# Expert weight streaming: grouped three-slab loads, identity slot order and separate readiness semaphores for the first, steady and last loads

A Trainium2 kernel in raw Bass, reviewed for correctness before it was run.

## The reference

~~~python
import math
import jax, jax.numpy as jnp
from jax import lax
import numpy as np
D_MODEL = 1024
BATCH = 1
SEQ = 256
DEPTH = 2
MEM_LEN = 256
EPS = 1e-6
SB_HEADS = 8
SB_HEAD_DIM = 64
SB_WIDTH = SB_HEADS * SB_HEAD_DIM
SB_BLOCK = 128
GLA_HEADS = 4
GLA_DK = 64
GLA_DV = 128
GLA_KW = GLA_HEADS * GLA_DK
GLA_VW = GLA_HEADS * GLA_DV
GLA_GATE_RANK = 16
GLA_GATE_TAU = 16.0
GLA_CHUNK = 64
CA_HEADS = 4
CA_HEAD_DIM = 128
CA_WIDTH = CA_HEADS * CA_HEAD_DIM
N_BRANCH = 3
IN_SPLITS = (SB_WIDTH, SB_WIDTH, SB_WIDTH, GLA_KW, GLA_KW, GLA_VW, GLA_GATE_RANK, GLA_VW, CA_WIDTH, N_BRANCH * D_MODEL)
IN_WIDTH = 3 * SB_WIDTH + 2 * GLA_KW + 2 * GLA_VW + GLA_GATE_RANK + CA_WIDTH + N_BRANCH * D_MODEL
D_FF = 2816
N_EXPERTS = 8
TOP_K = 2
D_FF_EXPERT = 3584
N_DENSE = (DEPTH + 1) // 2
N_MOE = DEPTH // 2
kernel_name = 'hybrid_sb_gla_memxattn_moe_trunk'
def rms_norm(x, g):
    xf = x.astype(jnp.float32)
    y = xf * lax.rsqrt(jnp.mean(xf * xf, axis=-1, keepdims=True) + EPS)
    return (y * g.astype(jnp.float32)).astype(x.dtype)
def split_heads(t, n):
    b, s, w = t.shape
    return t.reshape(b, s, n, w // n).transpose(0, 2, 1, 3)
def merge_heads(t):
    b, h, s, d = t.shape
    return t.transpose(0, 2, 1, 3).reshape(b, s, h * d)
def stick_breaking_attention(q, k, v):
    s_len, d = q.shape[2], q.shape[3]
    scale = d ** -0.5
    outs = []
    for i in range(s_len // SB_BLOCK):
        q0 = i * SB_BLOCK
        q1 = q0 + SB_BLOCK
        qb = q[:, :, q0:q1].astype(jnp.float32)
        kb = k[:, :, :q1].astype(jnp.float32)
        z = jnp.einsum('bhtd,bhsd->bhts', qb, kb) * scale
        causal = jnp.arange(q1)[None, :] < jnp.arange(q0, q1)[:, None]
        log_beta = jax.nn.log_sigmoid(z)
        log_1m_beta = jnp.where(causal, log_beta - z, 0.0)
        tail = lax.cumsum(log_1m_beta, axis=3, reverse=True) - log_1m_beta
        w = jnp.where(causal, jnp.exp(log_beta + tail), 0.0)
        outs.append(jnp.einsum('bhts,bhsd->bhtd', w.astype(v.dtype), v[:, :, :q1]))
    return jnp.concatenate(outs, axis=2)
def gla_chunked(q, k, v, log_a):
    b_, h_, s_len, dk = q.shape
    dv = v.shape[-1]
    c = GLA_CHUNK
    n = s_len // c
    qf = q.astype(jnp.float32).reshape(b_, h_, n, c, dk) * (dk ** -0.5)
    kf = k.astype(jnp.float32).reshape(b_, h_, n, c, dk)
    vf = v.astype(jnp.float32).reshape(b_, h_, n, c, dv)
    cum = jnp.cumsum(log_a.astype(jnp.float32).reshape(b_, h_, n, c, dk), axis=3)
    cum_last = cum[:, :, :, -1:, :]
    q_dec = qf * jnp.exp(cum)
    k_inv = kf * jnp.exp(-cum)
    k_end = kf * jnp.exp(cum_last - cum)
    tri = jnp.tril(jnp.ones((c, c), dtype=bool))
    scores = jnp.where(tri, jnp.einsum('bhnid,bhnjd->bhnij', q_dec, k_inv), 0.0)
    o_intra = jnp.einsum('bhnij,bhnjv->bhniv', scores, vf)
    kv_chunk = jnp.einsum('bhnjd,bhnjv->bhndv', k_end, vf)
    decay_chunk = jnp.exp(cum_last[:, :, :, 0, :])
    def step(state, inp):
        dec, kv = inp
        return dec[..., None] * state + kv, state
    _, states = lax.scan(step, jnp.zeros((b_, h_, dk, dv), jnp.float32),
                         (jnp.moveaxis(decay_chunk, 2, 0), jnp.moveaxis(kv_chunk, 2, 0)))
    states = jnp.moveaxis(states, 0, 2)
    o_inter = jnp.einsum('bhnid,bhndv->bhniv', q_dec, states)
    return (o_intra + o_inter).reshape(b_, h_, s_len, dv).astype(v.dtype)
def memory_cross_attention(q, mk, mv):
    d = q.shape[-1]
    s = jnp.einsum('bhtd,bhmd->bhtm', q.astype(jnp.float32), mk.astype(jnp.float32)) * (d ** -0.5)
    p = jax.nn.softmax(s, axis=-1)
    return jnp.einsum('bhtm,bhmd->bhtd', p.astype(mv.dtype), mv)
def hybrid_mixer(x, mem, norm_g, w_in, sb_q_g, sb_k_g, gla_a_up, gla_a_b, gla_o_g, ca_q_g, ca_k_g,
                 mem_norm_g, w_mem_kv, w_br_sb, w_br_gla, w_br_ca, w_out):
    b_, s_len, dm = x.shape
    h = rms_norm(x, norm_g)
    proj = h @ w_in
    offsets = np.cumsum(IN_SPLITS)[:-1].tolist()
    sb_q, sb_k, sb_v, g_q, g_k, g_v, g_a, g_r, ca_q, gates = jnp.split(proj, offsets, axis=-1)
    q_a = rms_norm(split_heads(sb_q, SB_HEADS), sb_q_g)
    k_a = rms_norm(split_heads(sb_k, SB_HEADS), sb_k_g)
    o_a = merge_heads(stick_breaking_attention(q_a, k_a, split_heads(sb_v, SB_HEADS)))
    log_a = jax.nn.log_sigmoid((g_a @ gla_a_up + gla_a_b).astype(jnp.float32)) / GLA_GATE_TAU
    o_b = gla_chunked(split_heads(g_q, GLA_HEADS), split_heads(g_k, GLA_HEADS),
                      split_heads(g_v, GLA_HEADS), split_heads(log_a, GLA_HEADS))
    o_b = merge_heads(rms_norm(o_b, gla_o_g)) * jax.nn.silu(g_r)
    mkv = rms_norm(mem, mem_norm_g) @ w_mem_kv
    m_k, m_v = jnp.split(mkv, 2, axis=-1)
    q_c = rms_norm(split_heads(ca_q, CA_HEADS), ca_q_g)
    k_c = rms_norm(split_heads(m_k, CA_HEADS), ca_k_g)
    o_c = merge_heads(memory_cross_attention(q_c, k_c, split_heads(m_v, CA_HEADS)))
    g = jax.nn.sigmoid(gates.astype(jnp.float32)).astype(x.dtype).reshape(b_, s_len, N_BRANCH, dm)
    merged = g[:, :, 0] * (o_a @ w_br_sb) + g[:, :, 1] * (o_b @ w_br_gla) + g[:, :, 2] * (o_c @ w_br_ca)
    return merged @ w_out
def swiglu(h, w_gate_up, w_down):
    gt, up = jnp.split(h @ w_gate_up, 2, axis=-1)
    return (jax.nn.silu(gt) * up) @ w_down
def moe_swiglu(h, w_router, w_gate_up, w_down):
    b_, s_len, dm = h.shape
    t = h.reshape(-1, dm)
    logits = (t @ w_router).astype(jnp.float32)
    top_val, top_idx = lax.top_k(logits, TOP_K)
    top_w = jax.nn.softmax(top_val, axis=-1)
    combine = jnp.sum(jax.nn.one_hot(top_idx, N_EXPERTS, dtype=jnp.float32) * top_w[..., None], axis=1)
    combine = combine.astype(t.dtype)
    y = jnp.zeros_like(t)
    for e in range(N_EXPERTS):
        y = y + combine[:, e:e + 1] * swiglu(t, w_gate_up[e], w_down[e])
    return y.reshape(b_, s_len, dm)
def setup_inputs(seed: int = 0) -> dict:
    key = jax.random.key(seed)
    ks = jax.random.split(key, 24)
    f32 = jnp.float32
    L = DEPTH
    def nrm(k, shape, fan_in):
        return jax.random.normal(k, shape, f32) * (fan_in ** -0.5)
    def gain(k, shape):
        return 1.0 + 0.1 * jax.random.normal(k, shape, f32)
    return {
        'x': jax.random.normal(ks[0], (BATCH, SEQ, D_MODEL), f32),
        'mem': jax.random.normal(ks[1], (BATCH, MEM_LEN, D_MODEL), f32),
        'mix_norm_g': gain(ks[2], (L, D_MODEL)),
        'w_in': nrm(ks[3], (L, D_MODEL, IN_WIDTH), D_MODEL),
        'sb_q_g': gain(ks[4], (L, SB_HEAD_DIM)),
        'sb_k_g': gain(ks[5], (L, SB_HEAD_DIM)),
        'gla_a_up': nrm(ks[6], (L, GLA_GATE_RANK, GLA_KW), GLA_GATE_RANK),
        'gla_a_b': 0.1 * jax.random.normal(ks[7], (L, GLA_KW), f32),
        'gla_o_g': gain(ks[8], (L, GLA_DV)),
        'ca_q_g': gain(ks[9], (L, CA_HEAD_DIM)),
        'ca_k_g': gain(ks[10], (L, CA_HEAD_DIM)),
        'mem_norm_g': gain(ks[11], (L, D_MODEL)),
        'w_mem_kv': nrm(ks[12], (L, D_MODEL, 2 * CA_WIDTH), D_MODEL),
        'w_br_sb': nrm(ks[13], (L, SB_WIDTH, D_MODEL), SB_WIDTH),
        'w_br_gla': nrm(ks[14], (L, GLA_VW, D_MODEL), GLA_VW),
        'w_br_ca': nrm(ks[15], (L, CA_WIDTH, D_MODEL), CA_WIDTH),
        'w_out': nrm(ks[16], (L, D_MODEL, D_MODEL), D_MODEL),
        'ffn_norm_g': gain(ks[17], (L, D_MODEL)),
        'ff_w_gate_up': nrm(ks[18], (N_DENSE, D_MODEL, 2 * D_FF), D_MODEL),
        'ff_w_down': nrm(ks[19], (N_DENSE, D_FF, D_MODEL), D_FF),
        'moe_w_router': nrm(ks[20], (N_MOE, D_MODEL, N_EXPERTS), D_MODEL),
        'moe_w_gate_up': nrm(ks[21], (N_MOE, N_EXPERTS, D_MODEL, 2 * D_FF_EXPERT), D_MODEL),
        'moe_w_down': nrm(ks[22], (N_MOE, N_EXPERTS, D_FF_EXPERT, D_MODEL), D_FF_EXPERT),
    }
def reference(x, mem, mix_norm_g, w_in, sb_q_g, sb_k_g, gla_a_up, gla_a_b, gla_o_g, ca_q_g, ca_k_g,
              mem_norm_g, w_mem_kv, w_br_sb, w_br_gla, w_br_ca, w_out, ffn_norm_g,
              ff_w_gate_up, ff_w_down, moe_w_router, moe_w_gate_up, moe_w_down):
    for layer in range(DEPTH):
        x = x + hybrid_mixer(x, mem, mix_norm_g[layer], w_in[layer], sb_q_g[layer], sb_k_g[layer],
                             gla_a_up[layer], gla_a_b[layer], gla_o_g[layer], ca_q_g[layer], ca_k_g[layer],
                             mem_norm_g[layer], w_mem_kv[layer], w_br_sb[layer], w_br_gla[layer],
                             w_br_ca[layer], w_out[layer])
        h = rms_norm(x, ffn_norm_g[layer])
        j = layer // 2
        if layer % 2 == 0:
            x = x + swiglu(h, ff_w_gate_up[j], ff_w_down[j])
        else:
            x = x + moe_swiglu(h, moe_w_router[j], moe_w_gate_up[j], moe_w_down[j])
    return x
_drawn_inputs = setup_inputs
def setup_inputs(seed=0):
    import zlib
    import numpy as np
    out = dict(_drawn_inputs(seed))
    spreads = {}
    factors = {'ca_q_g': 2.844}
    for name, (base, spread) in spreads.items():
        noise = np.random.default_rng([zlib.crc32(name.encode()), seed]).standard_normal(out[name].shape)
        drawn = base * np.exp(spread * noise) if base else spread * noise
        out[name] = __import__('jax').numpy.asarray(drawn.astype(out[name].dtype))
    for name, factor in factors.items():
        out[name] = (out[name] * factor).astype(out[name].dtype)
    return out
~~~

## The kernel before

This version passed the check below.

Parts that the change does not touch are left out, as marked.

~~~python
from contextlib import ExitStack
import concourse.bass as bass
from concourse import mybir
F32 = mybir.dt.float32
F32R = mybir.dt.float32r
I32 = mybir.dt.int32
U32 = mybir.dt.uint32
ALU = mybir.AluOpType
ACT = mybir.ActivationFunctionType
AX = mybir.AxisListType
P = 128
SEQ, DM, MEM = 256, 1024, 256
NT = SEQ // P
KT = DM // P
LAYERS = 2
EPS = 1e-6
BW = 512
SB_HEADS, SB_DH = 8, 64
GLA_HEADS, GLA_DK, GLA_DV, GLA_CHUNK, GATE_RANK, GATE_TAU = 4, 64, 128, 64, 16, 16.0
CA_HEADS, CA_DH = 4, 128
BRANCHES = 3
D_FF, EXPERTS, D_EXP = 2816, 8, 3584
C_SBQ, C_SBK, C_SBV, C_GQK, C_GV = 0, BW, 2 * BW, 3 * BW, 4 * BW
C_GA = C_GV + GLA_HEADS * GLA_DV
C_GR = C_GA + GATE_RANK
C_CAQ = C_GR + GLA_HEADS * GLA_DV
C_GATE = C_CAQ + CA_HEADS * CA_DH
SLAB = 1024
RAW, SPLIT = 5, 5
AHEAD = SPLIT - 1
CA_DELAY = 4
GROUP = 4
EXP_SLAB = 2048
EXP_RAW = 21
FF_BLOCKS = [(c, min(BW, D_FF - c)) for c in range(0, D_FF, BW)]
FF_PARTS = [FF_BLOCKS[:3], FF_BLOCKS[3:]]
FF_KT = 3 * BW // P
STEP = [(c, min(DM, D_EXP - c)) for c in range(0, D_EXP, DM)]
STEPS = len(STEP)
GU = [KT * 2 * w // EXP_SLAB for _, w in STEP]
DN = [w // P * DM // EXP_SLAB for _, w in STEP]
EXP_SLABS = sum(GU) + sum(DN)
HT = DM // P
LANE, LANES = 32, 4
OUT = DM // LANES
HT_END = STEP[-1][1] // P
assert EXP_SLABS % EXP_RAW == 0
def blocks_of(i):
    return BLOCKS_AT[i] if type(i) is int and i < len(BLOCKS_AT) else FEW_BLOCKS
def column(n):
    return slice(n, n + 1) if type(n) is int else bass.ds(n, 1)
def is_first(i):
    return type(i) is int and i == 0
WIDE_BLOCKS, FEW_BLOCKS = 3, 2
CAP, FEW = WIDE_BLOCKS * LANE, FEW_BLOCKS * LANE
BLOCKS_AT = (3, 2, 3, 2, 3, 3, 2)
FEW_SLOTS = EXPERTS - BLOCKS_AT.count(WIDE_BLOCKS)
RANK_OF_SLOT = (0, 1, 5, 2, 6, 7, 3, 4)
OVER = 6
SLOTS = EXPERTS + OVER
TURNS = 4
BIAS = 32
GAINS = 16 * LAYERS * 10
class Product:
    def __init__(self, name, layer, kind, lhs, slabs, width, banks, taker):
        self.name, self.layer, self.kind, self.lhs = name, layer, kind, lhs
        self.slabs, self.width, self.banks, self.taker = slabs, width, banks, taker
        n = len(slabs)
        if name.startswith("branch") or name == "out":
            sizes = [min(GROUP, n - i) for i in range(0, n, GROUP)]
        elif name == "ff_down":
            sizes = [GROUP] + [1] * (n - 2 * GROUP) + [GROUP]
        else:
# ... lines 74 to 78 left out
def product_table(w_in, w_mem_kv, w_br, w_out, ff_gu, ff_down):
    table = []
    def add(name, layer, kind, lhs, slabs, width, banks, taker):
        p = Product(name, layer, kind, lhs, slabs, width, banks, taker)
        p.first = sum(len(q.slabs) for q in table)
        p.end = p.first + len(slabs)
        p.before = [q for q in table if q.banks & banks][-3:]
        p.nth = sum(q.taker == taker for q in table) + 1
# ... lines 87 to 90 left out
    def cols(name, layer, w, c, width, lhs, taker, pair=None):
# ... lines 92 to 95 left out
        if width < 256:
            slabs = [v]
        else:
            n = SLAB // width
            slabs = [v[:, k:k + n, :] for k in range(0, KT, n)]
        add(name, layer, "cols", lhs, slabs, width, pairs[pair], taker)
    def rows(name, layer, w, r, n, lhs, banks):
        slabs = [w[r + P * k:r + P * (k + 1), :] for k in range(n)]
        add(name, layer, "rows", lhs, slabs, DM, banks, "rows")
    for l in range(LAYERS):
        cols("mem_k", l, w_mem_kv[l], 0, BW, "xt0", "act")
# ... lines 107 to 125 left out
def trunk(nc, x_in, mem_in, mix_norm_g, w_in, sb_q_g, sb_k_g, gla_a_up, gla_a_b, gla_o_g, ca_q_g,
          ca_k_g, mem_norm_g, w_mem_kv, w_br_sb, w_br_gla, w_br_ca, w_out, ffn_norm_g, ff_gate_up,
          ff_down, moe_router, moe_slabs, out):
    table = product_table(w_in, w_mem_kv, (w_br_sb, w_br_gla, w_br_ca), w_out, ff_gate_up[0],
                          ff_down[0])
    flat = [s for p in table for s in p.slabs]
    PRE = len(flat)
    tokens = x_in[0].rearrange("(t p) d -> p t d", p=P)
    memory_in = mem_in[0].rearrange("(t p) d -> p t d", p=P)
    result = out[0].rearrange("(t p) d -> p t d", p=P)
    with ExitStack() as ctx:
        def sb(name, shape, dt=F32):
            return ctx.enter_context(nc.sbuf_tensor(name, shape, dt))
        def sem(name):
            return ctx.enter_context(nc.semaphore(name))
# ... lines 141 to 154 left out
        token_no = sb("token_no", [P, NT, 2])
        slot_i = sb("slot_i", [1, 1 + EXPERTS + OVER], I32)
        topu = sb("topu", [P, NT, EXPERTS], U32)
        token_of = sb("token_of", [P, 1], I32)
        route_w = sb("route_w", [P, KT, EXPERTS])
        with ExitStack() as trunk_only:
            def early(name, shape, dt=F32):
                return trunk_only.enter_context(nc.sbuf_tensor(name, shape, dt))
# ... lines 163 to 176 left out
            w_hi = early("w_hi", [P, SPLIT, SLAB], F32R)
            w_lo = early("w_lo", [P, SPLIT, SLAB], F32R)
            gain = early("gain", [P, DM])
            r1 = early("r1", [P, 8192], F32R)
            hn = early("hn", [P, NT, DM])
            xt0 = early("xt0", [P, 2, KT, SEQ], F32R)
            tri = early("tri", [P, 2, P], F32R)
            a_up = early("a_up", [BIAS + 1, LAYERS, GLA_HEADS * GLA_DK])
        exp_raw = sb("exp_raw", [P, EXP_RAW, EXP_SLAB])
        with nc.sbuf_tensor("xg_tok", [P, DM], F32) as xg_tok:
            pass
        yf = sb("yf", [P, DM])
        hs = sb("hs", [P, DM])
        xf = sb("xf", [P, KT, CAP])
        hf = sb("hf", [P, 2, 2 * WIDE_BLOCKS, P])
        sel = sb("sel", [P, NT, P])
        selT = sb("selT", [P, WIDE_BLOCKS, SEQ])
        small = sb("small", [P, 1536])
        PLACES = (0, 1, 2, 3, 4, 20, 5, 6, 7, 17, 18, 9, 10, 11, 12, 13, 14, 15, 8, 16, 19)
        assert sorted(PLACES) == list(range(EXP_RAW))
        exp_slots = [exp_raw[:, n, :] for n in PLACES]
        route_x = exp_raw[:, 19, :].rearrange("p (t k c) -> p t k c", t=NT, k=KT)
        xt1 = r1[:, 0:4096].rearrange("p (s k t) -> p s k t", s=2, k=KT)
        ot = [r1[:, 4096 + 2048 * i:6144 + 2048 * i].rearrange("p (s k t) -> p s k t", s=2, k=4)
              for i in range(2)]
        ht = r1[:, 0:2 * FF_KT * SEQ].rearrange("p (s k t) -> p s k t", s=2, k=FF_KT)
        sb_parts = r1[:, 6144:6144 + 2 * 768].rearrange("p (s h n) -> p s h n", s=2, h=2)
        def view(a, *dims):
            n = 1
            for d in dims:
                n *= d
            v = scr[:, a:a + n]
            names = "abc"[:len(dims)]
            if len(dims) == 1:
                return v
            return v.rearrange(f"p ({' '.join(names)}) -> p {' '.join(names)}",
                               **{k: d for k, d in zip(names[1:], dims[1:])})
        sb_u, sb_w, sb_e = view(0, 2, 384), view(768, 2, 384), view(1536, 2, 384)
        la, lg = view(0, NT, 256), view(512, NT, 256)
# ... lines 216 to 231 left out
        E = EXPERTS
# ... lines 233 to 247 left out
        pa = ctx.enter_context(nc.psum_tensor("pa", [P, 4 * BW], F32))
        ps = ctx.enter_context(nc.psum_tensor("ps", [P, 4 * BW], F32))
        raw_ready = [sem(f"raw_ready{i}") for i in range(RAW)]
        hi_ready, lo_ready, slab_used = sem("hi_ready"), sem("lo_ready"), sem("slab_used")
        taken = {"act": sem("act_took"), "dve": sem("dve_took"), "rows": sem("tile_took")}
        tile_done, left_done = sem("tile_done"), sem("left_done")
        side_ready, side_free = sem("side_ready"), sem("side_free")
        first_tile = [sem("mem_tile0_loaded"), sem("mem_tile1_loaded")]
        mem_reloaded, first_gain = sem("mem_reloaded"), sem("first_gain")
        x_loaded, gain_loaded, gains_loaded = (sem(n) for n in (
            "x_loaded", "gain_loaded", "gains_loaded"))
        consts = sem("consts")
        norm_sq, norm_ms, norm_rs, norm_done = (sem(f"norm_{n}") for n in ("sq", "ms", "rs", "done"))
        turn_ready, turn_hi, turn_lo = sem("turn_ready"), sem("turn_hi"), sem("turn_lo")
        head_ms, head_rs, head_scaled, head_done = (sem(f"head_{n}") for n in (
            "ms", "rs", "scaled", "done"))
        sb_sp, sb_uu, sb_um, sb_min, sb_exp, sb_wm, sb_hi, sb_tri, sb_u_hi, sb_u_lo = (
            sem(f"sb_{n}") for n in ("softplus", "u", "u_masked", "arg", "weight", "weight_masked",
                                     "hi", "tri", "u_hi", "u_lo"))
        gla_lg, gla_la, gla_exp, gla_dec, gla_sc, gla_zero, gla_mask, gla_state, \
            gla_o, gla_scaled, gla_hi = (sem(f"gla_{n}") for n in (
                "lg", "la", "exp", "dec", "scores", "zero", "masked", "states", "o",
                "scaled", "hi"))
        ca_max, ca_exp, ca_scaled, ca_pt, ca_ptv, ca_hi = (sem(f"ca_{n}") for n in (
            "max", "exp", "scaled", "pT_act", "pT_dve", "hi"))
        branch_lo = sem("branch_lo")
        merge_step = sem("merge_step")
        ff_h, ff_hi, ff_lo = (sem(f"ff_{n}") for n in ("h", "hi", "lo"))
        act_step, dve_step, pool_step = sem("act_step"), sem("dve_step"), sem("pool_step")
        r_const, r_assign, r_gap, r_wd, r_table = (sem(f"route_{n}") for n in (
            "consts", "assigned", "gap", "weights", "table"))
        route_loaded, route_h, route_turned, route_act, route_dve, route_logit, route_pos, \
            route_count = (sem(f"route_{n}") for n in (
                "w_loaded", "h", "turned", "x_act", "x_dve", "logits", "positions", "counts"))
        h_stored = sem("h_stored")
        sel_ready, token_found, token_ready, token_seen, token_loaded = (sem(n) for n in (
            "sel_ready", "token_found", "token_ready", "token_seen", "token_loaded"))
        gathered, x_act, x_dve, selt_turned, selt_ready = (sem(n) for n in (
            "gathered", "x_act", "x_dve", "selt_turned", "selt_ready"))
        e_silu, e_h, e_turned, e_act, e_dve, y_ready, scattered, added = (sem(n) for n in (
            "e_silu", "e_h", "e_turned", "e_act", "e_dve", "y_ready", "scattered", "added"))
        stored, tail_scattered = sem("stored"), sem("tail_scattered")
        more_ready = [sem(f"more_ready{i}") for i in range(EXP_RAW)]
        def slab_ready(i, j):
            return i * (16 * EXP_SLABS // EXP_RAW) + 16 * (j // EXP_RAW + 1)
        def lanes_wide(s):
            return STEP[s][1] // LANES
        def hidden_tiles(s):
            return lanes_wide(s) // P
        def turned_hidden(s):
            dst = ps[:, DM:2 * DM] if s < STEPS - 1 else pa[:, 3 * BW:4 * BW]
            return dst.rearrange("p (m c) -> p m c", c=P)
        def gate_up(s, h, blocks):
            w = lanes_wide(s)
            return pa[:, 0:blocks * BW].rearrange("p (b c) -> p b c", c=BW)[:, :, h * w:(h + 1) * w]
        def hidden_rows(s, blocks):
            w = lanes_wide(s)
            return hs[:, 0:blocks * w].rearrange("p (b c) -> p b c", c=w)
        def dve_number(i, s):
            wide = sum(b == WIDE_BLOCKS for b in BLOCKS_AT[:i])
            return wide * (STEPS - 1) + s + 1
        def lane(a, g):
            return a[g * LANE:(g + 1) * LANE]
# ... lines 311 to 316 left out
        h_rows = nc.dram_tensor("h_rows", [SEQ, DM], F32)
        sizes = []
        for p in table:
            for s in p.slabs:
                sizes.append(KT * p.width if p.width < 256 else SLAB)
        block = ctx.enter_context(nc.Block())
        def in_order(side_work, product, alone):
            waiting = []
            def side():
                while waiting:
                    try:
                        next(waiting[0][1])
                        return
                    except StopIteration:
                        waiting.pop(0)
            def finish(name=None):
                while waiting and (name is None or any(n == name for n, _ in waiting)):
                    side()
            alone["start"]()
            for p in table:
                if p.name == "mem_k":
                    finish()
                    alone["x_norm"](p.layer)
                    waiting.insert(0, ("x_turn", alone["x_turn"](p.layer)))
                elif p.name == "sb_q":
                    finish("x_turn")
                elif p.name in ("branch0", "branch1", "branch2"):
                    finish({"branch0": "sb", "branch1": "gla", "branch2": "ca"}[p.name])
                elif after_norm(p):
                    finish()
                    alone["ffn_tokens"](p.layer)
                elif p is last_down:
                    waiting.append(("memory", alone["memory"](p.layer + 1)))
                product(p, side, finish)
# ... lines 351 to 358 left out
        NORMED = ("mem_k", "sb_q", "sb_k", "ca_q")
        def split_slabs(p, splits_until, side, take, edge):
            for g, group in enumerate(p.groups):
                s = p.first + group[0] + 1 + AHEAD
                splits_until(s)
                if g not in p.by_tile:
                    side()
                    continue
                if g == 0:
                    edge("first")
                side()
                side()
# ... lines 371 to 379 left out
                side()
                if final and not first_out(p):
                    edge("tile1")
                side()
                if p.kind == "rows" and final and not first_out(p):
                    take(1)
                splits_until(s + 3)
# ... lines 387 to 395 left out
        LEFT, RIGHT = slice(0, BW), slice(BW, DM)
        LEFT_K, RIGHT_K = slice(0, KT // 2), slice(KT // 2, KT)
# ... lines 398 to 409 left out
        def head_dim(p):
            return SB_DH if p.name in ("sb_q", "sb_k") else CA_DH
        def hidden_before(p):
            return sum(len(FF_PARTS[i]) for i in range([q for q in table if q.name == "ff_down"]
                                                       .index(p)))
        def hidden_tile(p):
            c = [q for q in table if q.name == "ff_up"].index(p)
            part = [x for x in FF_PARTS if FF_BLOCKS[c] in x][0]
            return (FF_BLOCKS[c][0] - part[0][0]) // P
        @block.sync
        def _(sp):
            sp.dma_start(hn[:, 0, :], memory_in[:, 0, :]).then_inc(first_tile[0], 16)
            sp.dma_start(gain[:, :], mem_norm_g[0].rearrange("(o d) -> o d", o=1)
                         .broadcast_to([P, DM])).then_inc(first_gain, 16)
            sp.dma_start(hn[:, 1, :], memory_in[:, 1, :]).then_inc(first_tile[1], 16)
            EARLY = {20: 1, 16: 1, 15: 1, 13: 1, 12: 1, 10: 1, 4: 1, 3: 1, 2: 1, 1: 2}
            branch1 = [p for p in table if p.name == "branch1"][-1]
            last_gate = [p for p in table if p.name == "gate1"][-1]
            def expert_slabs(e, i):
                for j in range(EXP_SLABS):
                    if not is_first(i) or j >= EXP_RAW:
                        sp.wait_ge(slab_used, i * EXP_SLABS + (PRE + j - EXP_RAW + 1))
                    elif j == 0:
                        sp.wait_ge(branch_lo, BRANCHES + 1)
                    elif j == 1:
                        sp.wait_ge(branch_lo, BRANCHES + 2)
                    elif j == 4:
                        sp.wait_ge(ca_max, LAYERS)
                    elif j == 5:
                        sp.wait_ge(slab_used, branch1.end)
                    elif j == 6:
                        sp.wait_ge(branch_lo, BRANCHES + 3)
                    elif j == 9:
                        sp.wait_ge(slab_used, last_gate.end)
                    elif j == 11:
                        sp.wait_ge(lo_ready, PRE)
                    elif j == 13:
                        sp.wait_ge(slab_used, PRE)
                    elif j == 18:
                        sp.wait_ge(norm_done, NT * 3 * LAYERS)
                    elif j == 20:
                        sp.wait_ge(route_logit, NT)
                    sp.dma_start(exp_slots[j % EXP_RAW], moe_slabs[bass.ds(e, 1), j]
                                 .rearrange("e p n -> (e p) n"))\
                        .then_inc(more_ready[j % EXP_RAW], 16)
                    yield
            first_slabs = expert_slabs(0, 0)
            for s, src in enumerate(flat):
                if s == 2:
                    sp.dma_start(xs[:, :, :], tokens).then_inc(x_loaded, 16)
                if s == 8 * RAW:
                    sp.dma_start(route_w[:, :, :], moe_router[0].rearrange("(k p) n -> p k n", p=P))\
                        .then_inc(route_loaded, 16)
                if s >= RAW:
                    sp.wait_ge(lo_ready, s - RAW + 1)
                dst = raw_slot(s)[:, 0:sizes[s]]
                if len(src.shape) == 3:
                    dst = dst.rearrange("p (k n) -> p k n", k=src.shape[1])
                sp.dma_start(dst, src).then_inc(raw_ready[s % RAW], 16)
                for _ in range(EARLY.get(PRE - s, 0)):
                    next(first_slabs)
            for _ in first_slabs:
                pass
            sp.wait_ge(r_table, 1)
            slots = sp.value_load(slot_i[0:1, 0:1], min_val=EXPERTS, max_val=SLOTS)
            with sp.Fori(1, slots) as i:
                e = sp.value_load(slot_i[0:1, bass.ds(i + 1, 1)], min_val=0, max_val=EXPERTS - 1)
                for _ in expert_slabs(e, i):
                    pass
            for t in range(NT):
                sp.wait_ge(added, slots * NT + (t + 1))
                sp.dma_start(result[:, t, :], xs[:, t, :]).then_inc(stored, 16)
            sp.wait_ge(stored, NT * 16)
        @block.gpsimd
        def _(pool):
            steps = 0
            def link(ins):
                nonlocal steps
                steps += 1
                ins.then_inc(pool_step, 1)
                pool.wait_ge(pool_step, steps)
            gain_order = [g[l] for l in range(LAYERS) for g in (mem_norm_g, mix_norm_g, ffn_norm_g)]
            def load_gain(k):
                pool.wait_ge(norm_done, NT * k)
                pool.dma_start(gain[:, :], gain_order[k].rearrange("(o d) -> o d", o=1)
                               .broadcast_to([P, DM])).then_inc(gain_loaded, 16)
            def start():
# ... lines 497 to 561 left out
            def product(p, side, finish):
                for _ in p.slabs:
                    side()
                if p.name in NORMED:
# ... lines 566 to 663 left out
            def fetch_tokens(i):
                pool.wait_ge(token_ready, i + 1)
                pool.sem_inc(token_seen, 1)
                pool.indirect_dma_start(
                    out=xg_tok[:, :], out_offset=None, in_=h_rows[:, :],
                    in_offset=bass.IndirectOffsetOnAxis(ap=token_of[:, 0:1], axis=0),
                    bounds_check=SEQ - 1, oob_is_err=False).then_inc(token_loaded, 16)
            fetch_tokens(0)
            pool.wait_ge(r_table, 1)
            slots = pool.value_load(slot_i[0:1, 0:1], min_val=EXPERTS, max_val=SLOTS)
            with pool.Fori(1, slots) as i:
                fetch_tokens(i)
        @block.scalar
        def _(act):
# ... lines 678 to 683 left out
            def split(s):
                act.wait_ge(raw_ready[s % RAW], 16 * (s // RAW + 1))
                if s >= SPLIT:
                    act.wait_ge(slab_used, s - SPLIT + 1)
                n = sizes[s]
                dst, raw = w_hi[:, s % SPLIT, 0:n], raw_slot(s)[:, 0:n]
# ... lines 690 to 693 left out
            def splits_until(n):
                nonlocal done
                while done < min(n, PRE):
                    split(done)
                    done += 1
# ... lines 699 to 753 left out
            def edge(p, at):
                if (p.name, at) == ("branch2", "tile1"):
                    turned(xt0, ps, 0)
                elif (p.name, at) == ("out", "first") or (p is first_gate and at == "first"):
                    turned(xt0, ps, 1)
                elif (p.name, at) == ("out", "tile0"):
                    act.wait_ge(taken["rows"], residual("out", p.layer, 0))
                    square(xs, 0)
                elif first_out(p) and at == "tile1":
                    turned(xt0, ps, 0)
                elif last_out(p) and at == "tile1":
                    route_left(0, 1)
                    act.preload_act_table_set("exp_and_others")
# ... lines 767 to 772 left out
            def product(p, side, finish):
# ... lines 774 to 777 left out
                if p.taker != "act":
                    return
                act.wait_ge(slab_used, p.end)
                l = p.layer
                first_memory = l == 0 and p.name in ("mem_k", "mem_v")
# ... lines 783 to 958 left out
            def output(n, blocks):
                act.wait_ge(slab_used, n * EXP_SLABS + PRE)
                act.activation(yf[:, 0:blocks * OUT], ps[:, 0:blocks * OUT], ACT.Copy)\
                    .then_inc(y_ready, 1)
            def expert(i, blocks, blocks_ago, blocks_next):
# ... lines 964 to 971 left out
                for s in range(STEPS):
# ... lines 973 to 980 left out
                    used += GU[s]
                    act.wait_ge(slab_used, used)
                    act.activation(hidden_rows(s, blocks), gate_up(s, 0, blocks), ACT.Silu)\
                        .then_inc(e_silu, 1)
# ... lines 985 to 996 left out
        def _(dve):
# ... lines 998 to 1004 left out
            def splits_until(n):
                nonlocal done
                while done < min(n, PRE):
# ... lines 1008 to 1014 left out
                    dve.tensor_tensor(dst, raw, hi.bitcast(F32), ALU.subtract)\
                        .then_inc(lo_ready, 1)
                    done += 1
            visits = 0
# ... lines 1019 to 1120 left out
            def take(p, t):
# ... lines 1122 to 1125 left out
                elif not last_out(p):
                    dve.wait_ge(slab_used, p.end)
                count = NT * (p.nth - 1) + t + 1
                if last_out(p) and t == NT - 1:
# ... lines 1130 to 1134 left out
                    route_scale(0, 1)
                    dve.wait_ge(slab_used, p.end)
                    dve.tensor_tensor(xs[:, t, RIGHT], pa[:, t * DM + BW:(t + 1) * DM],
                                      xs[:, t, RIGHT], ALU.add).then_inc(taken["rows"], 1)
# ... lines 1139 to 1167 left out
            def product(p, side, finish):
# ... lines 1169 to 1173 left out
                if p.taker != "dve":
                    return
                dve.wait_ge(slab_used, p.end)
                if p.name == "ff_up":
                    b = min(p.banks)
# ... lines 1179 to 1504 left out
            def expert(i, blocks, blocks_next):
# ... lines 1506 to 1510 left out
                for s in range(STEPS):
# ... lines 1512 to 1519 left out
                    used += GU[s]
                    dve.wait_ge(slab_used, used)
                    dve.wait_ge(e_silu, i * STEPS + (s + 1))
                    dve.tensor_tensor(hidden_rows(s, blocks), gate_up(s, 1, blocks),
# ... lines 1524 to 1544 left out
        def _(pe):
# ... lines 1546 to 1552 left out
            norms = turns = ffs = 0
            def turn_tokens(normed, banks, t, first=False):
                nonlocal norms, turns
                if banks is ps and t == 0:
# ... lines 1557 to 1619 left out
            def merged_turn(l, t):
                pe.wait_ge(merge_step, NT * (BRANCHES * (l + 1) - 1) + t + 1)
                turn_tokens(False, ps, t)
            def passes(dst, hi, lo, m_hi, m_lo, first, last):
                pe.matmul(dst, hi, m_hi, start=first, stop=False)
                pe.matmul(dst, hi, m_lo, start=False, stop=False)
                return pe.matmul(dst, lo, m_hi, start=False, stop=last)
            def product(p, side, finish):
# ... lines 1628 to 1647 left out
                def multiply(n, tiles):
                    s = p.first + n
                    pe.wait_ge(lo_ready, s + 1)
                    if p.width < P:
                        for k in range(KT):
# ... lines 1653 to 1674 left out
                def multiply_halves(group, t):
                    for c in range(2):
                        for i, n in enumerate(group):
# ... lines 1678 to 1683 left out
                            if c == 1:
                                ins.then_inc(slab_used, 1)
                            if (c, i) == (1, 1):
                                route_turn(1, (0, KT // 2), 2 * NT + 3)
# ... lines 1688 to 1690 left out
                for g, group in enumerate(p.groups):
                    if g not in p.by_tile:
                        if g == 0:
                            ready(range(NT))
                        multiply(group[0], range(NT)).then_inc(slab_used, 1)
                        side()
                        continue
                    for t in range(NT):
# ... lines 1699 to 1705 left out
                        for i, n in enumerate(group):
                            ins = multiply(n, [t])
                            last = n == group[-1]
                            if t == NT - 1:
                                ins.then_inc(slab_used, 1)
                            elif last and p.kind == "rows" and g == len(p.groups) - 1:
                                ins.then_inc(tile_done, 1)
                            if i in ((1, 3), (1, 2))[t]:
                                side()
                            if t == 0 and g == 0 and i == 1:
                                if p.name == "out":
                                    merged_turn(p.layer, 1)
                                elif p is first_gate:
                                    turn_weighted(1)
                            if (p.name, t, i) == ("branch2", 1, 1):
# ... lines 1721 to 1954 left out
            def turn_choice(i, blocks):
                if not is_first(i):
                    pe.wait_ge(added, i * NT + NT)
                for b in range(blocks):
                    for t in range(NT):
                        for g in range(LANES):
                            at = DM + b * SEQ + t * P
                            ins = mm(lane(ps, g)[:, at:at + P], sel[:, t, b * LANE:(b + 1) * LANE],
                                     ident[:, :], t == 0 and b % 2 == 0, True)
                ins.then_inc(selt_turned, 1)
            def turn_tokens_of_next(i):
                pe.wait_ge(token_loaded, i * 16 + 16)
                for k in range(KT):
                    ins = pe.transpose(ps[:, DM + k * P:DM + (k + 1) * P],
                                       xg_tok[:, k * P:(k + 1) * P], ident[:, :])
                ins.then_inc(gathered, 1)
            def expert(i, blocks, blocks_ago):
                j = 0
                def gate_and_up(s, part):
                    nonlocal j
                    w = 2 * lanes_wide(s)
                    n = KT // GU[s]
                    for q in part:
                        pe.wait_ge(more_ready[j % EXP_RAW], slab_ready(i, j))
                        for kk in range(n):
                            k = q * n + kk
                            if is_first(i) and (s, k) == (0, KT // 2):
                                pe.wait_ge(x_dve, 1)
                            for b in range(blocks):
                                for g in range(LANES):
                                    c = kk * LANES * w + g * w
                                    ins = mm(lane(pa, g)[:, b * BW:b * BW + w],
                                             xf[:, k, b * LANE:(b + 1) * LANE],
                                             exp_slots[j % EXP_RAW][:, c:c + w],
                                             k == 0, k == KT - 1)
                        ins.then_inc(slab_used, 1)
                        j += 1
                def turn_hidden(s):
                    pe.wait_ge(e_h, i * STEPS + (s + 1))
                    for m in range(blocks * hidden_tiles(s)):
                        ins = pe.transpose(turned_hidden(s)[:, m, :], hs[:, m * P:(m + 1) * P],
                                           ident[:, :])
                    ins.then_inc(e_turned, 1)
                def hidden_moved(s):
                    pe.wait_ge(e_act, i * STEPS + (s + 1))
                    if blocks == WIDE_BLOCKS and s < STEPS - 1:
                        pe.wait_ge(e_dve, dve_number(i, s))
                def down(s, part):
                    nonlocal j
                    hidden_moved(s)
                    tiles = hidden_tiles(s)
                    n = EXP_SLAB // DM
                    for q in part:
                        pe.wait_ge(more_ready[j % EXP_RAW], slab_ready(i, j))
                        for kk in range(n):
                            k = q * n + kk
                            h, a = k // tiles, k % tiles
                            for b in range(blocks):
                                for g in range(LANES):
                                    c = kk * DM + g * OUT
                                    ins = mm(lane(ps, g)[:, b * OUT:(b + 1) * OUT],
                                             hf[:, s % 2, b * tiles + a, h * LANE:(h + 1) * LANE],
                                             exp_slots[j % EXP_RAW][:, c:c + OUT],
                                             s == 0 and k == 0 and b * OUT % BW == 0,
                                             s == STEPS - 1 and k == HT_END - 1)
                        ins.then_inc(slab_used, 1)
                        j += 1
                pe.wait_ge(x_act, i + 1)
                if not is_first(i):
                    pe.wait_ge(x_dve, i + 1)
                gate_and_up(0, range(4))
                if not is_first(i):
                    scatter_slot(i, blocks_ago)
                gate_and_up(0, range(4, 7))
# ... lines 2029 to 2049 left out
            pe.wait_ge(r_table, 1)
            slots = pe.value_load(slot_i[0:1, 0:1], min_val=EXPERTS, max_val=SLOTS)
            for i in range(1, len(BLOCKS_AT)):
                expert(i, blocks_of(i), blocks_of(i - 1))
# ... lines 2054 to 2061 left out
_INS = ["x", "mem", "mix_norm_g", "w_in", "sb_q_g", "sb_k_g", "gla_a_up", "gla_a_b", "gla_o_g",
        "ca_q_g", "ca_k_g", "mem_norm_g", "w_mem_kv", "w_br_sb", "w_br_gla", "w_br_ca", "w_out",
        "ffn_norm_g", "ff_w_gate_up", "ff_w_down", "moe_w_router"]
def expert_slabs_in_order(gate_up, down):
    import numpy as np
    slabs = np.empty((EXPERTS, EXP_SLABS, P, EXP_SLAB), gate_up.dtype)
    j = 0
    def put(rows):
        nonlocal j
        n = rows.shape[1] * rows.shape[3] // EXP_SLAB
        slabs[:, j:j + n].reshape(EXPERTS, n, P, rows.shape[1] // n, rows.shape[3])[:] = \
            rows.reshape(EXPERTS, n, rows.shape[1] // n, P, rows.shape[3]).transpose(0, 1, 3, 2, 4)
        j += n
    def gate_and_up(s):
        c, w = STEP[s]
        both = gate_up.reshape(EXPERTS, KT, P, 2, D_EXP)[:, :, :, :, c:c + w]
        both = both.reshape(EXPERTS, KT, P, 2, LANES, w // LANES).transpose(0, 1, 2, 4, 3, 5)
        put(both.reshape(EXPERTS, KT, P, 2 * w))
    def rows_of_down(s):
        c, w = STEP[s]
        put(down[:, c:c + w].reshape(EXPERTS, w // P, P, DM))
    for s in range(STEPS):
        gate_and_up(s)
        if 0 < s:
            rows_of_down(s - 1)
    rows_of_down(STEPS - 1)
    return slabs
def kernel(**inputs):
    import numpy as np
    from concourse import bacc
    from concourse.bass_utils import run_bass_kernel_spmd
    nc = bacc.Bacc("TRN2", target_bir_lowering=False, num_devices=1)
    arrays, args = {}, []
    for name in _INS + ["moe_slabs"]:
        if name == "moe_slabs":
            a = expert_slabs_in_order(np.asarray(inputs["moe_w_gate_up"])[0],
                                      np.asarray(inputs["moe_w_down"])[0])
        else:
            a = np.ascontiguousarray(inputs[name])
        arrays[f"in_{name}"] = a
        args.append(nc.dram_tensor(f"in_{name}", a.shape, mybir.dt.from_np(a.dtype),
                                   kind="ExternalInput").ap())
    out = nc.dram_tensor("out", [1, SEQ, DM], F32, kind="ExternalOutput").ap()
    trunk(nc, *args, out)
    return run_bass_kernel_spmd(nc, [arrays], core_ids=[0]).results[0]["out"]
~~~

## The change

The expert weights are now fetched three slabs per DMA, so each steady-state transfer moves 3 MiB and the sync engine issues fewer descriptors and waits. The host packs the slabs so that three of them lie side by side in each partition row. The first 21 slabs still arrive singly, in the order in which their places in SBUF come free, and the last three slabs of each expert are also loaded singly so that the ring's end is not held up. The tensor engine waits on one semaphore per group, with separate semaphores for the first and last slabs.

~~~diff
--- before.py
+++ after.py
@@ -30,9 +30,9 @@
 AHEAD = SPLIT - 1
 CA_DELAY = 4
 GROUP = 4
 EXP_SLAB = 2048
-EXP_RAW = 21
+EXP_RAW, LOAD = 21, 3
 FF_BLOCKS = [(c, min(BW, D_FF - c)) for c in range(0, D_FF, BW)]
 FF_PARTS = [FF_BLOCKS[:3], FF_BLOCKS[3:]]
 FF_KT = 3 * BW // P
 STEP = [(c, min(DM, D_EXP - c)) for c in range(0, D_EXP, DM)]
@@ -43,9 +43,9 @@
 HT = DM // P
 LANE, LANES = 32, 4
 OUT = DM // LANES
 HT_END = STEP[-1][1] // P
-assert EXP_SLABS % EXP_RAW == 0
+assert EXP_SLABS % EXP_RAW == 0 and EXP_RAW % LOAD == 0
 def blocks_of(i):
     return BLOCKS_AT[i] if type(i) is int and i < len(BLOCKS_AT) else FEW_BLOCKS
 def column(n):
     return slice(n, n + 1) if type(n) is int else bass.ds(n, 1)
@@ -191,11 +191,9 @@
         hf = sb("hf", [P, 2, 2 * WIDE_BLOCKS, P])
         sel = sb("sel", [P, NT, P])
         selT = sb("selT", [P, WIDE_BLOCKS, SEQ])
         small = sb("small", [P, 1536])
-        PLACES = (0, 1, 2, 3, 4, 20, 5, 6, 7, 17, 18, 9, 10, 11, 12, 13, 14, 15, 8, 16, 19)
-        assert sorted(PLACES) == list(range(EXP_RAW))
-        exp_slots = [exp_raw[:, n, :] for n in PLACES]
+        exp_slots = [exp_raw[:, n, :] for n in range(EXP_RAW)]
         route_x = exp_raw[:, 19, :].rearrange("p (t k c) -> p t k c", t=NT, k=KT)
         xt1 = r1[:, 0:4096].rearrange("p (s k t) -> p s k t", s=2, k=KT)
         ot = [r1[:, 4096 + 2048 * i:6144 + 2048 * i].rearrange("p (s k t) -> p s k t", s=2, k=4)
               for i in range(2)]
@@ -286,11 +284,21 @@
             "gathered", "x_act", "x_dve", "selt_turned", "selt_ready"))
         e_silu, e_h, e_turned, e_act, e_dve, y_ready, scattered, added = (sem(n) for n in (
             "e_silu", "e_h", "e_turned", "e_act", "e_dve", "y_ready", "scattered", "added"))
         stored, tail_scattered = sem("stored"), sem("tail_scattered")
-        more_ready = [sem(f"more_ready{i}") for i in range(EXP_RAW)]
-        def slab_ready(i, j):
-            return i * (16 * EXP_SLABS // EXP_RAW) + 16 * (j // EXP_RAW + 1)
+        first_ready = [sem(f"first_ready{i}") for i in range(EXP_RAW)]
+        more_ready = [sem(f"more_ready{i}") for i in range(EXP_RAW // LOAD)]
+        end_ready = [sem(f"end_ready{i}") for i in range(LOAD)]
+        END = EXP_SLABS - LOAD
+        def load_ready(i, j):
+            return i * (16 * EXP_SLABS // EXP_RAW) + 16 * (j // EXP_RAW)
+        def wait_slab(pe, i, j):
+            if is_first(i) and j < EXP_RAW:
+                pe.wait_ge(first_ready[j], 16)
+            elif j >= END:
+                pe.wait_ge(end_ready[j - END], i * 16 + 16)
+            elif j % LOAD == 0:
+                pe.wait_ge(more_ready[j % EXP_RAW // LOAD], load_ready(i, j))
         def lanes_wide(s):
             return STEP[s][1] // LANES
         def hidden_tiles(s):
             return lanes_wide(s) // P
@@ -424,37 +432,47 @@
             sp.dma_start(hn[:, 1, :], memory_in[:, 1, :]).then_inc(first_tile[1], 16)
             EARLY = {20: 1, 16: 1, 15: 1, 13: 1, 12: 1, 10: 1, 4: 1, 3: 1, 2: 1, 1: 2}
             branch1 = [p for p in table if p.name == "branch1"][-1]
             last_gate = [p for p in table if p.name == "gate1"][-1]
-            def expert_slabs(e, i):
-                for j in range(EXP_SLABS):
-                    if not is_first(i) or j >= EXP_RAW:
-                        sp.wait_ge(slab_used, i * EXP_SLABS + (PRE + j - EXP_RAW + 1))
-                    elif j == 0:
+            def first_slabs():
+                for j in (0, 1, 2, 3, 4, 20, 5, 6, 7, 17, 18, 9, 10, 11, 12, 13, 14, 15, 8, 16, 19):
+                    if j == 0:
                         sp.wait_ge(branch_lo, BRANCHES + 1)
                     elif j == 1:
                         sp.wait_ge(branch_lo, BRANCHES + 2)
                     elif j == 4:
                         sp.wait_ge(ca_max, LAYERS)
+                    elif j == 20:
+                        sp.wait_ge(slab_used, branch1.end)
                     elif j == 5:
-                        sp.wait_ge(slab_used, branch1.end)
-                    elif j == 6:
                         sp.wait_ge(branch_lo, BRANCHES + 3)
+                    elif j == 17:
+                        sp.wait_ge(slab_used, last_gate.end)
                     elif j == 9:
-                        sp.wait_ge(slab_used, last_gate.end)
+                        sp.wait_ge(lo_ready, PRE)
                     elif j == 11:
-                        sp.wait_ge(lo_ready, PRE)
-                    elif j == 13:
                         sp.wait_ge(slab_used, PRE)
-                    elif j == 18:
+                    elif j == 8:
                         sp.wait_ge(norm_done, NT * 3 * LAYERS)
-                    elif j == 20:
+                    elif j == 19:
                         sp.wait_ge(route_logit, NT)
-                    sp.dma_start(exp_slots[j % EXP_RAW], moe_slabs[bass.ds(e, 1), j]
+                    sp.dma_start(exp_slots[j], moe_slabs[0, j // LOAD, :, j % LOAD, :])\
+                        .then_inc(first_ready[j], 16)
+                    yield
+            def expert_slabs(e, i):
+                for j in range(EXP_RAW if is_first(i) else 0, END, LOAD):
+                    sp.wait_ge(slab_used, i * EXP_SLABS + (PRE + j + LOAD - EXP_RAW))
+                    n = j % EXP_RAW
+                    sp.dma_start(exp_raw[:, n:n + LOAD, :].rearrange("p a n -> p (a n)"),
+                                 moe_slabs[bass.ds(e, 1), j // LOAD]
+                                 .rearrange("e p a n -> (e p) (a n)"))\
+                        .then_inc(more_ready[n // LOAD], 16)
+                for j in range(END, EXP_SLABS):
+                    sp.wait_ge(slab_used, i * EXP_SLABS + (PRE + j + 1 - EXP_RAW))
+                    sp.dma_start(exp_slots[j % EXP_RAW], moe_slabs[bass.ds(e, 1), j // LOAD, :, j % LOAD, :]
                                  .rearrange("e p n -> (e p) n"))\
-                        .then_inc(more_ready[j % EXP_RAW], 16)
-                    yield
-            first_slabs = expert_slabs(0, 0)
+                        .then_inc(end_ready[j - END], 16)
+            first = first_slabs()
             for s, src in enumerate(flat):
                 if s == 2:
                     sp.dma_start(xs[:, :, :], tokens).then_inc(x_loaded, 16)
                 if s == 8 * RAW:
@@ -466,17 +484,17 @@
                 if len(src.shape) == 3:
                     dst = dst.rearrange("p (k n) -> p k n", k=src.shape[1])
                 sp.dma_start(dst, src).then_inc(raw_ready[s % RAW], 16)
                 for _ in range(EARLY.get(PRE - s, 0)):
-                    next(first_slabs)
-            for _ in first_slabs:
+                    next(first)
+            for _ in first:
                 pass
+            expert_slabs(0, 0)
             sp.wait_ge(r_table, 1)
             slots = sp.value_load(slot_i[0:1, 0:1], min_val=EXPERTS, max_val=SLOTS)
             with sp.Fori(1, slots) as i:
                 e = sp.value_load(slot_i[0:1, bass.ds(i + 1, 1)], min_val=0, max_val=EXPERTS - 1)
-                for _ in expert_slabs(e, i):
-                    pass
+                expert_slabs(e, i)
             for t in range(NT):
                 sp.wait_ge(added, slots * NT + (t + 1))
                 sp.dma_start(result[:, t, :], xs[:, t, :]).then_inc(stored, 16)
             sp.wait_ge(stored, NT * 16)
@@ -1974,9 +1992,9 @@
                     nonlocal j
                     w = 2 * lanes_wide(s)
                     n = KT // GU[s]
                     for q in part:
-                        pe.wait_ge(more_ready[j % EXP_RAW], slab_ready(i, j))
+                        wait_slab(pe, i, j)
                         for kk in range(n):
                             k = q * n + kk
                             if is_first(i) and (s, k) == (0, KT // 2):
                                 pe.wait_ge(x_dve, 1)
@@ -2004,9 +2022,9 @@
                     hidden_moved(s)
                     tiles = hidden_tiles(s)
                     n = EXP_SLAB // DM
                     for q in part:
-                        pe.wait_ge(more_ready[j % EXP_RAW], slab_ready(i, j))
+                        wait_slab(pe, i, j)
                         for kk in range(n):
                             k = q * n + kk
                             h, a = k // tiles, k % tiles
                             for b in range(blocks):
@@ -2084,9 +2102,10 @@
         gate_and_up(s)
         if 0 < s:
             rows_of_down(s - 1)
     rows_of_down(STEPS - 1)
-    return slabs
+    slabs = slabs.reshape(EXPERTS, EXP_SLABS // LOAD, LOAD, P, EXP_SLAB)
+    return np.ascontiguousarray(slabs.transpose(0, 1, 3, 2, 4))
 def kernel(**inputs):
     import numpy as np
     from concourse import bacc
     from concourse.bass_utils import run_bass_kernel_spmd
~~~

## The check

The check is the build for the chip, then a run in the instruction-level simulator with its race detector on. The run must end, and the outputs must be finite and agree with the reference within bounds. The ways it can end:

A. it passes
B. a data race: two accesses to the same memory (SBUF, PSUM or DRAM) that nothing orders, a PSUM bank conflict among them
C. a semaphore race: a wait that different increments can meet, or an increment or clear that is not ordered with a wait and can change what the wait sees
D. deadlock or hang: instructions wait on each other for ever, whether the build finds the cycle, the simulator stops, or the run times out
E. NaN or inf turns up in an output or on the way
F. wrong values: finite, but they differ from the reference by more than the check allows
G. a read of memory that was never written or still holds another tile's data, or an access out of bounds
H. the build refuses the kernel: no space, an operand or instruction that the hardware rules do not allow, or a check of the builder such as low-precision accumulation
I. the chip stops the program with an error

## The review, before the run

**Sizes.** `STEP` has widths 1024, 1024, 1024, 512. So `GU` is 8, 8, 8, 4 and `DN` is 4, 4, 4, 2, which makes `EXP_SLABS` 42. With `EXP_RAW` 21 and `LOAD` 3 there are seven groups of places, and `END` is 39.

**First loads.** The new order in `first_slabs` is the old `PLACES` list, and slab number now equals place. Each guard moved with its place:
- Old 5 is place 20 (`branch1.end`), and old 6 is place 5.
- Old 9 is place 17, old 11 is place 9, and old 13 is place 11.
- Old 18 is place 8, and old 20 is place 19 (`route_logit`).

The number of `next(first)` calls is unchanged. Each `first_ready[j]` receives 16 once and is waited on once at 16. Safe.

**Overwriting places.** A group load at `j` waits for `i * EXP_SLABS + (PRE + j + LOAD - EXP_RAW)`. For i = 0, j = 21 that is `PRE + 3`, so slabs 0 to 2 are consumed before places 0 to 2 are rewritten. For i = 1, j = 18 it is `PRE + 42`, so slabs 39 to 41 of the previous expert are consumed. The single loads wait for the exact slab. No race found.

**Layout.** The host array becomes [8, 14, 128, 3, 2048]. `(e p) (a n)` matches `exp_raw[:, n:n + LOAD, :]` flattened, and the single loads index `j // LOAD` and `j % LOAD`. The matmul operands still use `exp_slots[j % EXP_RAW]`. Safe.

**Semaphore total.** The readiness array grows from 21 to 31, and the listed total is about 134, well under the 256 per core in the Trainium skill.

**`end_ready`.** Each of the three gets one load per trip, and the wait is `i * 16 + 16`. This matches for every i.

**`more_ready[0..5]`.** Trip 0 adds 16 to each (j = 21, 24, ..., 36). Every later trip adds 32. `load_ready(0, 21)` is 16, `load_ready(1, 0)` is 32 and `load_ready(1, 21)` is 48. All match.

**`more_ready[6]`, the place to trust least.** This semaphore covers places 18 to 20. Its second load in a trip would be j = 39, but `range(EXP_RAW if is_first(i) else 0, END, LOAD)` stops before 39, and slabs 39 to 41 signal `end_ready`. In trip 0 the j = 18 slabs signal `first_ready`, so `more_ready[6]` is still 0 when trip 0 ends. In trip 1 it gets one increment, at j = 18, and reaches 16. A DMA's completion adds only the stated 16 (the Trainium skill, "DMA: Bandwidth & Descriptors").

The wait does not know this. In `wait_slab`, j = 18 takes `pe.wait_ge(more_ready[j % EXP_RAW // LOAD], load_ready(i, j))`, and `load_ready(1, 18)` is `1 * 32 + 16 * 0`, which is 32. The formula assumes two loads per trip for every group, and the last group has only one.

**Can another load supply the missing 16?** The tensor engine stops before slab 18 of expert 1, the third slab of `down(0, ...)`, with `slab_used` at `PRE + 42 + 18`. The sync engine can still issue j = 36, which needs `PRE + 42 + 36 + 3 - 21`, exactly `PRE + 60`. It then waits for j = 39 at `PRE + 42 + 19`, which is `PRE + 61`. That slab is the one the tensor engine is holding. The next increment of `more_ready[6]` is in trip 2, behind this wait. Both engines wait for ever, and the loop always reaches trip 1 because `slots` is at least `EXPERTS`.

**What could fail earlier.** Expert 0 uses only `first_ready`, groups 0 to 5 and `end_ready`, and all of those match. Each repeated wait is separated by `slab_used`, so no semaphore race shows. The access patterns are plain, with 24 KiB contiguous rows on 128 partitions. Numerics are untouched.

Chances: A 2%, B 1%, C 1%, D 93%, E 0.5%, F 0.5%, G 0.5%, H 1%, I 0.5%.

Forecast: D

## The result

The version deadlocked.

~~~text
DeadlockException: Deadlock detected!
simulate(): machine quiescent with 52 timeline(s) still parked — deadlock:
  core 0 I-1012: parked on SemWait { wait: SyncWait { sync_type: semaphore, id: 185, ant_name: Some("token_ready"), wait_mode: sem_ge_reg, wait_value: None, wait_reg: Some("Pool_tmp_1009") }, receive_overhead_ns: 8 }
  core 0 I-13778: parked on SemWait { wait: SyncWait { sync_type: semaphore, id: 107, ant_name: Some("slab_used"), wait_mode: sem_ge_reg, wait_value: None, wait_reg: Some("SP_tmp_693") }, receive_overhead_ns: 0 }
  core 0 I-2164: parked on SemWait { wait: SyncWait { sync_type: semaphore, id: 195, ant_name: Some("e_turned"), wait_mode: sem_ge_imm, wait_value: Some(6), wait_reg: None }, receive_overhead_ns: 8 }
  core 0 I-2166: parked on DeviceAcquire { device: Engine { engine: Activation, component: WAIT_STAGE }, role: OTHER, parts: DeviceParts { mask: 65535, mode: 0 } }
  core 0 I-2168: parked on DeviceAcquire { device: Engine { engine: Activation, component: WAIT_STAGE }, role: OTHER, parts: DeviceParts { mask: 65535, mode: 0 } }
  core 0 I-2170: parked on DeviceAcquire { device: Engine { engine: Activation, component: WAIT_STAGE }, role: OTHER, parts: DeviceParts { mask: 65535, mode: 0 } }
  core 0 I-2172: parked on DeviceAcquire { device: Engine { engine: Activation, component: WAIT_STAGE }, role: OTHER, parts: DeviceParts { mask: 65535, mode: 0 } }
  core 0 I-2174: parked on DeviceAcquire { device: Engine { engine: Activation, component: WAIT_STAGE }, role: OTHER, parts: DeviceParts { mask: 65535, mode: 0 } }
  core 0 I-2176: parked on DeviceAcquire { device: Engine { engine: Activation, component: WAIT_STAGE }, role: OTHER, parts: DeviceParts { mask: 65535, mode: 0 } }
  core 0 I-2178: parked on DeviceAcquire { device: Engine { engine: Activation, component: WAIT_STAGE }, role: OTHER, parts: DeviceParts { mask: 65535, mode: 0 } }
  core 0 I-2180: parked on DeviceAcquire { device: Engine { engine: Activation, component: WAIT_STAGE }, role: OTHER, parts: DeviceParts { mask: 65535, mode: 0 } }
  core 0 I-2188: parked on DeviceAcquire { device: Engine { engine: Activation, component: ISSUE_QUEUE }, role: OTHER, parts: DeviceParts { mask: 65535, mode: 0 } }
  core 0 I-3697: parked on SemWait { wait: SyncWait { sync_type: semaphore, id: 107, ant_name: Some("slab_used"), wait_mode: sem_ge_imm, wait_value: Some(298), wait_reg: None }, receive_overhead_ns: 11 }
  core 0 I-9092: parked on DeviceAcquire { device: Engine { engine: PE, component: W
~~~

## The repair

A later version passed the same check. Against the failing version:

~~~diff
--- before.py
+++ after.py
@@ -284,18 +284,20 @@
             "gathered", "x_act", "x_dve", "selt_turned", "selt_ready"))
         e_silu, e_h, e_turned, e_act, e_dve, y_ready, scattered, added = (sem(n) for n in (
             "e_silu", "e_h", "e_turned", "e_act", "e_dve", "y_ready", "scattered", "added"))
         stored, tail_scattered = sem("stored"), sem("tail_scattered")
         first_ready = [sem(f"first_ready{i}") for i in range(EXP_RAW)]
         more_ready = [sem(f"more_ready{i}") for i in range(EXP_RAW // LOAD)]
         end_ready = [sem(f"end_ready{i}") for i in range(LOAD)]
         END = EXP_SLABS - LOAD
         def load_ready(i, j):
+            if j % EXP_RAW == END % EXP_RAW:
+                return i * 16
             return i * (16 * EXP_SLABS // EXP_RAW) + 16 * (j // EXP_RAW)
         def wait_slab(pe, i, j):
             if is_first(i) and j < EXP_RAW:
                 pe.wait_ge(first_ready[j], 16)
             elif j >= END:
                 pe.wait_ge(end_ready[j - END], i * 16 + 16)
             elif j % LOAD == 0:
                 pe.wait_ge(more_ready[j % EXP_RAW // LOAD], load_ready(i, j))
         def lanes_wide(s):
~~~

## Why

**The fault.** `wait_slab` expects more increments on the last group's semaphore than the sync engine produces. These lines cause it:

- The waiter computes `return i * (16 * EXP_SLABS // EXP_RAW) + 16 * (j // EXP_RAW)`. With `EXP_SLABS` 42 and `EXP_RAW` 21 this is 32 per trip, which means two group loads per trip on every semaphore.
- The producer runs `for j in range(EXP_RAW if is_first(i) else 0, END, LOAD)`. `END` is 39, so places 18 to 20 get a group load only at j = 18. Slabs 39 to 41 use the same places but signal `end_ready`.
- Trip 0 fills places 18 to 20 through `first_ready`, so `more_ready[6]` is still 0 when trip 0 ends.

**Code order.** On the sync engine in trip 1, the j = 18 load raises `more_ready[6]` to 16. Loads j = 21 to 36 follow on other semaphores, and then comes the wait for j = 39. The next load on `more_ready[6]` is j = 18 of trip 2, after that wait. On the tensor engine in trip 1, slabs 0 to 17 are consumed, and then `wait_slab` for j = 18 comes before that slab's matmuls and its `slab_used` increment.

**The cycle.** The tensor engine waits for `more_ready[6]` at `load_ready(1, 18)`, which is 32, while only 16 can arrive. `slab_used` stands at `PRE + 60`. The j = 36 load needs `PRE + 42 + 36 + 3 - 21`, which is exactly that, and passes. The j = 39 load needs `PRE + 61`, which is the increment of the slab the tensor engine has not started. Each waits for the other.

**The message.** The sync engine is parked on `slab_used` with a register value (`SP_tmp_693`), which places it inside its runtime loop, hence in trip 1 or later. An engine waits for `e_turned` at 6. `turn_hidden` raises it once per step, so 6 is step 1 of trip 1 (4 + 2).

Another instruction waits for `slab_used` at 298. Counting the product widths gives `PRE` = 228, and 298 = 228 + 42 + 28 is the end of the third gate-and-up step of expert 1. That count leans on table and `used` lines that are left out. The tensor engine would stand at 288.

**The repair.** The new branch, `if j % EXP_RAW == END % EXP_RAW:` with `return i * 16`, applies to j = 18, since j = 39 never reaches `load_ready`. Group 6 has received exactly i increments of 16 once trip i's load lands, so the wait now means that this trip's load has arrived.

This is a cure. The threshold equals the real count on every trip, and no wait is removed. It is the whole repair: the load grouping, host layout, slot order, `first_ready` and `end_ready` are unchanged, and the later version passed with them.

**Not settled.** The tool text breaks off at the tensor engine's entry, so its wait on `more_ready[6]` is not printed. It follows from the code, and from a passing repair that touches only that threshold.

## On a chip

Yes. The tensor engine would wait for a count that no instruction still able to run can supply, so the kernel would hang until the runtime's timeout. This rests on the code's own counts and on the Trainium skill, "Debugging Trainium Hangs", which lists unsatisfiable semaphore waits as a cause of hangs; no chip run is shown.

## The review in hindsight

The review was right on the letter, the semaphore and the trip. The deciding step was counting increments for each member of `more_ready` separately, not for the array as a whole. Groups 0 to 5 get 16 in trip 0 and 32 in each later trip, which fits `load_ready`. Group 6 gets 0 and then 16.

It then asked whether another load could supply the missing 16, and closed that with numbers: j = 36 passes at exactly `PRE + 60`, while j = 39 needs `PRE + 61`. That turned a wrong threshold into a proven cycle, and it also ruled out a late increment that would have let the run go on. The trip it named agrees with the `e_turned` wait at 6.

## What to carry to other kernels

When a change moves some loads of a ring onto a different semaphore, recount the increments for every remaining semaphore over the first, second and a general trip, and compare each with the wait formula. A formula with one rate for all members can fail for the one whose loads were moved. If a count falls short, the threshold is wrong in any case; to tell whether it hangs at that wait, check whether the producer can still run ahead far enough to supply it, or whether it waits on the very engine that is stuck.
